# A change to a kernel

A Trainium2 kernel in raw Bass. Each change is traced through the code before it is run; then its result is given, and at the end why.

## The inputs

From the reference program:

~~~python
D_MODEL = 1024
BATCH = 1
SEQ = 256
DEPTH = 1
HEAD_DIM = 64
MOBA_HEADS = 8
MOBA_WIDTH = MOBA_HEADS * HEAD_DIM
MOBA_BLOCK = 256
MOBA_TOPK = 3
MOBA_Q_CHUNK = 16
DIFF_HEADS = 4
DIFF_QK_DIM = HEAD_DIM
DIFF_V_DIM = 2 * HEAD_DIM
DIFF_WIDTH = DIFF_HEADS * DIFF_V_DIM
MIX_WIDTH = MOBA_WIDTH + DIFF_WIDTH
IN_SPLITS = (MOBA_WIDTH, MOBA_WIDTH, MOBA_WIDTH,
             DIFF_HEADS * 2 * DIFF_QK_DIM, DIFF_HEADS * 2 * DIFF_QK_DIM, DIFF_WIDTH)
IN_COLS = sum(IN_SPLITS)
ATTN_Q_BLOCK = 128
ROPE_THETA = 10000.0
EPS = 1e-6
NEG_INF = -1e30
PEER_HEADS = 8
PEER_NKEYS = 128
PEER_EXPERTS = PEER_NKEYS * PEER_NKEYS
PEER_DK = 256
PEER_HALF = PEER_DK // 2
PEER_TOPK = 16
PEER_TOK_CHUNK = 128
MEM_LEN = 256
N_BRANCH = 3
MIX_W = D_MODEL // 2
CONV_K = 3
SB_HEADS = 8
SB_HEAD_DIM = MIX_W // SB_HEADS
SB_BLOCK = 128
RET_HEADS = 4
RET_HEAD_DIM = MIX_W // RET_HEADS
RET_CHUNK = 128
XA_HEADS = 4
XA_HEAD_DIM = D_MODEL // XA_HEADS
D_FF = 4 * D_MODEL
ROPE_BASE = 10000.0
def setup_inputs(seed=0):
    out = dict(first_inputs(seed))
    for name, value in second_inputs(seed + 1).items():
        if name != "x":
            out[name + "_2"] = value
    return out
def setup_inputs(seed=0):
    import zlib
    import numpy as np
    out = dict(_drawn_inputs(seed))
    spreads = {}
    factors = {'attn_norm': 3.49,
     'q_norm_moba': 6.968,
     'k_norm_moba': 8.0,
     'q_norm_diff': 8.0,
     'k_norm_diff': 8.0,
     'lambda_k1': 183.936,
     'lambda_q2': 7.039,
     'lambda_k2': 8.0,
     'moba_out_gain': 7.491,
     'diff_out_gain': 8.0,
     'ffn_norm': 8.0,
     'norm_mix_g_2': 3.257,
     'b_gate_2': 8.0,
     'conv_b_2': 7.764,
     'ret_norm_g_2': 8.0,
     'norm_xa_g_2': 8.0,
     'norm_mem_g_2': 8.0,
     'norm_mlp_g_2': 16.607,
     'final_g_2': 21.632,
     'lambda_q1': 64.0}
    for name, (base, spread) in spreads.items():
        noise = np.random.default_rng([zlib.crc32(name.encode()), seed]).standard_normal(out[name].shape)
        drawn = base * np.exp(spread * noise) if base else spread * noise
        out[name] = __import__('jax').numpy.asarray(drawn.astype(out[name].dtype))
    for name, factor in factors.items():
        out[name] = (out[name] * factor).astype(out[name].dtype)
    return out
~~~

## The kernel

This version passes the check below. Parts that the changes do not touch are left out, as marked.

~~~python
from contextlib import ExitStack
import numpy as np
import concourse.bass as bass
from concourse import mybir
F32 = mybir.dt.float32
F32R = mybir.dt.float32r
U32 = mybir.dt.uint32
ALU = mybir.AluOpType
ACT = mybir.ActivationFunctionType
AX = mybir.AxisListType.X
P = 128
D = 1024
KT = D // P
T = 256
TT = T // P
# ... lines 16 to 21 left out
SC = 384
PEER_H, PEER_K, NKEY = 8, 16, 128
EXPERTS = NKEY * NKEY
UNITS = TT * PEER_H
# ... lines 26 to 37 left out
MIX_AT = [MIX_TURNED + 12 + 2 * i for i in range(4)]
DIAGS = 8
# ... lines 40 to 51 left out
FIRST = {}
N_CHUNKS = 0
for _name, _n in STREAM:
    FIRST[_name] = N_CHUNKS
# ... lines 56 to 82 left out
NORMS = ["attn", "mem", "ffn", "mix", "xa", "mlp", "final"]
# ... lines 84 to 88 left out
    return sum(n for at, n in KEY_PIECES.items() if at < step)
def plan():
    order = []
    def add(key, chunk=None):
        order.append((key, chunk))
# ... lines 94 to 96 left out
    def natural(name, n_cols, kc, first):
        for n in range(n_cols):
            for t in range(TT):
                early = name in BEFORE.values() and n == n_cols - 1 and t == 0
                add((name, n, t), None if early else first + (n + 1) * kc - 1)
    def transposed(name, n, first):
        for c in range(n):
            add((name, c), first + 2 * c + 1)
# ... lines 105 to 127 left out
            add(("pv", HEAD_ORDER[step - 4]))
    for g in MIX_ORDER[:2]:
        add(("mixT", g))
    for n in range(2):
        for t in range(TT):
            early = n == 1 and t == 0
            add(("w_out", n, t), None if early else FIRST["w_out"] + (7 if n else 5))
    for g in MIX_ORDER[2:]:
# ... lines 136 to 142 stand in the diff
    for n in range(2):
        for key, chunk in values(n):
            add(key, chunk)
    for n in range(2):
        add(("xk_late", n), FIRST["xk_late"] + 2 * n + 1)
    for q in range(2):
        add(("mixh", 0, q))
# ... lines 150 to 201 left out
    for key, chunk in order:
# ... lines 203 to 209 left out
        else:
            among = key[0] in ("query", "sub", "xv", "xk_late") or key in (("mixh", 0, 0), ("mixh", 0, 1), ("in_nat", 0, 0))
            first = key[0] == "w_in" or key[:2] == ("attn", "hT")
# ... lines 213 to 250 left out
        elif name in NORMS:
# ... lines 252 to 255 left out
def build(nc, x_in, mem_in, stream, sub_keys, experts, ffn_rows, c1_in, c2_in, c3_in, fg_in, out):
    at = plan()
    with ExitStack() as ctx:
        sems = {}
        def S(name):
            if name not in sems:
                sems[name] = ctx.enter_context(nc.semaphore(name))
            return sems[name]
# ... lines 264 to 290 left out
        banks = [ctx.enter_context(nc.psum_tensor(f"bank{b}", [P, 512], F32)) for b in range(8)]
        slot_loaded = [S(f"slot_loaded{s}") for s in range(RING)]
        bank_evacuated = [S(f"bank_evacuated{b}") for b in range(8)]
        chunk_done, result_done = S("chunk_done"), S("result_done")
        def A(off, n):
            return arena[:, off:off + n]
        def con(name):
            o, n = C1[name]
            return c1[:, o:o + n]
# ... lines 300 to 308 left out
        rstd = {m: stats(TT) for m in NORMS}
# ... lines 310 to 341 left out
        queryT = A(6144, 1024).rearrange("p (h w t) -> p h w t", h=2, w=2)
        subk = A(8192, 2048).rearrange("p (j n) -> p j n", j=16)
        scores = A(10240, 4096).rearrange("p (h t w n) -> p h t w n", h=8, t=TT, w=2)
        top_s = A(14336, 32).rearrange("p (w n) -> p w n", w=2)
        top_u = A(14368, 32).bitcast(U32).rearrange("p (w n) -> p w n", w=2)
        top_f = A(14400, 32).rearrange("p (w n) -> p w n", w=2)
        pos_u = A(14432, 16).bitcast(U32)
        half_u = A(14464, 32).bitcast(U32).rearrange("p (w n) -> p w n", w=2)
        half_f = A(14496, 32).rearrange("p (w n) -> p w n", w=2)
# ... lines 351 to 353 left out
        cand = A(14592, 256)
        same = A(14848, 512)
        best_s = A(15360, 256).rearrange("p (u n) -> p u n", u=UNITS)
# ... lines 357 to 393 left out
        def open_bank(pe, key):
            bank, uses = at[key][0]
            if uses:
                pe.wait_ge(bank_evacuated[bank], uses)
            return banks[bank]
        def take(eng, key):
            (bank, _), chunk, results, _ = at[key]
            if key[0] == "y":
                eng.wait_ge(S("y_done"), 2 * key[1] + key[2] + 1)
            elif chunk is None:
                eng.wait_ge(result_done, results)
            else:
                eng.wait_ge(chunk_done, chunk + 1)
            return banks[bank]
        def evac_sem(key):
            return bank_evacuated[at[key][0][0]]
        def wait_evacuated(eng, key):
            bank, uses = at[key][0]
            eng.wait_ge(bank_evacuated[bank], uses + 1)
# ... lines 413 to 421 left out
            def mark(self, ins):
                ins.then_inc(self.sem, 1)
                self.n += 1
            def sync(self):
                if self.n:
                    self.eng.wait_ge(self.sem, self.n)
            def link(self, ins):
                self.mark(ins)
                self.sync()
# ... lines 431 to 437 left out
        seq = {m: i for i, m in enumerate(NORMS)}
# ... lines 439 to 458 left out
        def _(pe):
            def weight(c, cols):
                return w_part(w_hi_mem, c, cols), w_part(w_lo_mem, c, cols)
            def wait_weight(c):
                pe.wait_ge(S("lo_made"), c + 1)
# ... lines 464 to 467 left out
            def natural(name, kc, n, lhs, first, ready=None):
                out_t = [open_bank(pe, (name, n, t)) for t in range(TT)]
                def pair(i, t):
                    for kk in range(2):
                        k = 2 * i + kk
                        mm = product(out_t[t][:, :], [part[:, t * P:(t + 1) * P] for part in lhs(k)],
# ... lines 474 to 477 left out
                for i in range(kc - tail):
                    wait_weight(first + n * kc + i)
                    if ready:
                        ready(i)
                    for t in range(TT):
                        mm = pair(i, t)
                    mm.then_inc(chunk_done, 1)
                if tail:
                    for i in range(kc - tail, kc):
                        wait_weight(first + n * kc + i)
                        mm = pair(i, 0)
                    mm.then_inc(result_done, 1)
                    for i in range(kc - tail, kc):
                        pair(i, 1).then_inc(chunk_done, 1)
            def transposed_into(out_, c, ready, rhs):
                for k in range(KT):
                    if ready and k % 2 == 0:
                        ready(k // 2)
                    mm = product(out_, weight(c, slice(k * P, (k + 1) * P)), rhs(k), k == 0, k == KT - 1)
                mm.then_inc(chunk_done, 1)
            def transposed(name, pair, ready=None, rhs=lambda k: hT[k]):
                bank = open_bank(pe, (name, pair))
                for j in range(2):
                    c = FIRST[name] + 2 * pair + j
                    wait_weight(c)
                    transposed_into(bank[:, j * T:(j + 1) * T], c, ready if j == 0 else None, rhs)
# ... lines 504 to 506 left out
            def turn(key, parts, busy=0, ready=None):
# ... lines 508 to 511 left out
                for i, part in enumerate(parts):
                    mm = pe.transpose(bank[:, i * P:(i + 1) * P], part, ident)
                mm.then_inc(result_done, 1)
            def norm(name, src):
                four = [open_bank(pe, (name, "hT", g)) for g in range(4)]
                for t in range(TT):
# ... lines 518 to 525 left out
                    for g in range(4):
                        for i in range(2):
                            k = 2 * g + i
                            mm = pe.transpose(four[g][:, i * T + t * P:i * T + (t + 1) * P],
                                              src[:, t, k * P:(k + 1) * P], ident)
                        if t == TT - 1:
                            mm.then_inc(result_done, 1)
            def normed(name):
                return lambda g: wait_evacuated(pe, (name, "hT", g))
            def h_(k):
                return hT[k]
            def h_1(k):
# ... lines 538 to 548 left out
            def score(m, busy=0):
# ... lines 550 to 557 left out
                pe.matmul(bank[:, P:SC], qkT[q][r:r + 64, pair, P:T], qkT[k][r:r + 64, pair, 0:T],
                          start=True, stop=True).then_inc(result_done, 1)
# ... lines 560 to 563 left out
            def attend(key, probs, v, w):
# ... lines 565 to 567 left out
                pe.matmul(bank[:, w:2 * w], probs[:, 2 * P:SC], v[1], start=False, stop=True)\
                  .then_inc(result_done, 1)
# ... lines 570 to 573 left out
            def memory(piece):
# ... lines 575 to 580 left out
                mm = product(xk_banks[i // 2][:, i % 2 * T:(i % 2 + 1) * T], weight(c, slice(k * P, (k + 1) * P)),
                             hT[k], k == 0, k == KT - 1)
                if k == KT - 1:
                    mm.then_inc(chunk_done, 1)
# ... lines 585 to 610 left out
            def out_pair(i, t):
                n, g = OUT_CHUNKS[i]
                for kk in range(2):
                    k = 2 * g + kk
                    mm = product(out_banks[n, t][:, :], [part[:, t * P:(t + 1) * P] for part in hT_1[k]],
                                 weight(FIRST["w_out"] + i, slice(kk * 512, (kk + 1) * 512)),
                                 k == 4, k == 3)
                return mm
            turn_mix(0)
            out_banks = {(n, t): open_bank(pe, ("w_out", n, t)) for n in range(2) for t in range(TT)}
            keep_busy(out_banks[0, 0], 4)
            for i in range(6):
# ... lines 623 to 627 left out
                for t in range(TT):
                    mm = out_pair(i, t)
                mm.then_inc(chunk_done, 1)
            for i in range(6, 8):
                wait_weight(FIRST["w_out"] + i)
                mm = out_pair(i, 0)
            mm.then_inc(result_done, 1)
            for i in range(6, 8):
# ... lines 636 to 641 stand in the diff
                for t in range(TT):
                    for w in range(2):
                        i = 2 * t + w
                        mm = pe.matmul(bank[:, i * P:(i + 1) * P], queryT[:, h % 2, w, t * P:(t + 1) * P],
# ... lines 646 to 653 stand in the diff
                wait_weight(FIRST["xv0"] + i)
                for tile in range(TT):
                    for kk in range(2):
                        k = 2 * (i % 4) + kk
                        mm = product(xv_banks[tile][:, :], [part[:, tile * P:(tile + 1) * P] for part in hT[k]],
                                     weight(FIRST["xv0"] + i, slice(kk * 512, (kk + 1) * 512)), k == 0, k == KT - 1)
                mm.then_inc(chunk_done, 1)
# ... lines 661 to 664 left out
            def first_columns(i, t, out_):
                wait_weight(FIRST["in_nat"] + i)
                wait_evacuated(pe, ("mixh", t, i // 2))
                for kk in range(2):
                    k = 2 * i + kk
                    mm = product(out_[:, :], [part[:, t * P:(t + 1) * P] for part in hT[k]],
                                 weight(FIRST["in_nat"] + i, slice(kk * 512, (kk + 1) * 512)), k == 0, k == KT - 1)
                return mm
            for t in range(TT):
                y_banks = [open_bank(pe, ("y", t, half)) for half in range(2)]
                if t == 0:
                    keep_busy(y_banks[0], 22)
                n_tile = PEER_H * PEER_K
                for i in range(n_tile):
                    slot = t * n_tile + i
                    if slot in (CHUNK_AT[-12], CHUNK_AT[-8]):
                        xv_banks = [open_bank(pe, ("xv", int(slot == CHUNK_AT[-8]), tile)) for tile in range(TT)]
                    if slot in CHUNK_AT:
# ... lines 683 to 692 left out
                        else:
                            if j == 0:
                                q_bank = open_bank(pe, ("query", h))
                            wait_weight(FIRST["query"] + 2 * h + j)
# ... lines 697 to 702 left out
                    if slot in MIX_AT:
                        if slot == MIX_AT[0]:
                            first_bank = open_bank(pe, ("in_nat", 0, 0))
                        mm = first_columns(MIX_AT.index(slot), 0, first_bank)
                        if slot == MIX_AT[-1]:
                            mm.then_inc(result_done, 1)
                    pe.wait_ge(S("diag_made"), slot + 1)
                    for half in range(2):
                        mm = pe.matmul(y_banks[half][:, :], diag[:, slot % DIAGS, :],
                                       rows_buf[BUFFER[slot]][:, D + 512 * half:D + 512 * half + 512],
                                       start=(i == 0), stop=(i == n_tile - 1))
                        if i == n_tile - 1:
                            mm.then_inc(S("y_done"), 1)
                    if i < n_tile - 1:
                        mm.then_inc(S("slot_used"), 1)
# ... lines 718 to 720 left out
            for i in range(4):
                first_columns(i, 1, first_bank).then_inc(chunk_done, 1)
# ... lines 723 to 734 left out
            def score_T(key, kT_, qT_):
                bank = open_bank(pe, key)
                pe.matmul(bank[:, 0:T], kT_[:, 0:P], qT_, start=True, stop=True)
                pe.matmul(bank[:, T:SC], kT_[:, P:T], qT_[:, P:T], start=True, stop=True)\
                  .then_inc(result_done, 1)
# ... lines 740 to 757 left out
            for h in range(8):
# ... lines 759 to 764 left out
                pe.matmul(bank[:, T:SC], tri, ebuf[:, h, T:SC], start=True, stop=True).then_inc(result_done, 1)
            for c in range(6, 12):
                transposed("in_gate", c)
            for q in range(2):
                bank = open_bank(pe, ("so", q))
                for i in range(4):
# ... lines 771 to 776 left out
                    mm = pe.matmul(o[:, 64:128], a[:, T:SC], v[1], start=False, stop=True)
                mm.then_inc(result_done, 1)
# ... lines 779 to 786 left out
            for n in range(3):
# ... lines 788 to 790 left out
                for c in range(2):
                    for half in range(2):
# ... lines 793 to 795 left out
                        for dd in range(2):
                            for k in range(4):
                                mm = product(bank[:, dd * T:(dd + 1) * T],
                                             weight(ch, slice(k * 256 + dd * P, k * 256 + (dd + 1) * P)),
                                             (brT[n][:, 0, k, :], brT[n][:, 1, k, :]), k == 0, k == 3)
                        mm.then_inc(chunk_done, 1)
# ... lines 802 to 809 left out
            for h in range(4):
                bank = open_bank(pe, ("xs", h))
                for t in range(TT):
                    for kk in range(2):
                        mm = pe.matmul(bank[:, t * T:(t + 1) * T], xqT[:, 2 * h + kk, t * P:(t + 1) * P],
                                       mkT[:, 2 * h + kk, :], start=(kk == 0), stop=(kk == 1))
                mm.then_inc(result_done, 1)
            for step in range(5):
# ... lines 818 to 825 left out
                for dd in range(2):
                    for m in range(2):
                        mm = pe.matmul(bank[:, dd * T:(dd + 1) * T],
# ... lines 829 to 840 left out
        def _(act):
            own = Own(act, "act_own")
            made = [0]
            def hi_parts(last):
                while made[0] <= min(last, N_CHUNKS - 1):
                    c = made[0]
                    act.wait_ge(slot_loaded[c % RING], 16 * (c // RING + 1))
                    if c >= RING:
                        act.wait_ge(chunk_done, c - RING + 1)
# ... lines 850 to 852 left out
            def hi_before(key):
                last = at[key][3]
                ahead = last + RING - 1 if last >= 0 else 1
                hi_parts(min(ahead, FIRST["query"] + 2 * AHEAD_HEADS - 1) if key[0] in ("query", "sub") else ahead)
            def copy_out(key, dst, scale=1.0, n=512, last=True, src=None):
                hi_before(key)
                bank = take(act, key)
                ins = nc.scalar.activation(dst, bank[:, 0:n] if src is None else src(bank), ACT.Copy, scale=scale)
                if last:
                    ins.then_inc(evac_sem(key), 1)
            def split_hi(key, dsts, gains=None):
                hi_before(key)
                bank = take(act, key)
                for i, dst in enumerate(dsts):
                    ins = nc.scalar.activation(dst[0], bank[:, i * T:(i + 1) * T], ACT.Copy,
                                               scale=1.0 if gains is None else gains[i])
# ... lines 869 to 889 left out
            def sub_out(h):
                hi_before(("sub", h))
                act.wait_ge(S("rstd"), 2 * seq["ffn"] + TT)
                bank = take(act, ("sub", h))
                for t in range(TT):
                    ins = nc.scalar.activation(scores[:, h, t, :, :], bank[:, 256 * t:256 * t + 256], ACT.Copy,
                                               scale=rstd["ffn"][:, t:t + 1])
                ins.then_inc(evac_sem(("sub", h)), 1)
            def norm_out(name, gcol):
                for g in range(4):
                    ks = (2 * g, 2 * g + 1)
# ... lines 901 to 905 left out
            for n in range(6):
                for t in range(TT):
# ... lines 908 to 912 left out
                    else:
                        act.wait_ge(S("rstd"), 2 * seq["attn"] + t + 1)
                        copy_out(("w_in", n, t), proj1[n][:, t, :], rstd["attn"][:, t:t + 1])
                if n < 4:
                    hi_parts(FIRST["w_in"] + 4 * n + 3 + RING)
                    act.wait_ge(S("head_means"), n + 1)
                    nc.scalar.activation(head_root[n], head_mean[n], ACT.Sqrt, scale=0.25).then_inc(S("head_roots"), 1)
# ... lines 920 to 922 left out
                if n == 4:
                    for t in range(TT):
                        act.wait_ge(S("rstd"), 2 * seq["mem"] + t + 1)
# ... lines 926 to 933 left out
            def exps(m):
                wait_evacuated(act, ("score", m))
                nc.scalar.activation(pm[:, m, 0:P], pm[:, m, 0:P], ACT.Exp, bias=nmax[:, 2 * m:2 * m + 1],
                                     scale=-1.0, accum_out=psums[:, 2 * m:2 * m + 1])
                nc.scalar.activation(pm[:, m, P:SC], pm[:, m, P:SC], ACT.Exp, bias=nmax[:, 2 * m + 1:2 * m + 2],
                                     scale=-1.0, accum_out=psums[:, 2 * m + 1:2 * m + 2]).then_inc(S("exps"), 1)
# ... lines 940 to 950 left out
            def mix_hi(g):
                ks = (2 * g, 2 * g + 1)
                split_hi(("mixT", g), [hT_1[k] for k in ks], [ghead[:, k:k + 1] for k in ks])
            for step in range(13):
# ... lines 955 to 966 left out
                if step >= 1:
                    u = HEAD_ORDER[step - 1]
                    if u not in TURNED_BY_DVE:
                        copy_out(("pT", u), pT[:, u, :], n=SC)
# ... lines 971 to 979 left out
            act.dma_start(subk, sub_keys).then_inc(S("subk_loaded"), 16)
            act.dma_start(gain_rows, ffn_rows).then_inc(S("gain_loaded"), 16)
            hi_parts(LAST["w_out"])
            sumsq("ffn", xs, xn, (0,))
            norm_out("ffn", con("g_ffn"))
            sumsq("ffn", xs, xn, (1,))
            def gate_exps(u):
                act.wait_ge(S("gate_args"), u + 1)
                nc.scalar.activation(gates[:, 16 * u:16 * u + 16], best_s[:, u, :], ACT.Exp,
                                     bias=neg_best[:, u:u + 1], accum_out=gsum[:, u:u + 1])\
                  .then_inc(S("gate_exps"), 1)
            def weigh(slot, count=BATCH):
# ... lines 992 to 994 left out
                act.wait_ge(S("gates_ready"), slot // PEER_K + 1)
                for i in range(slot, slot + count):
                    own.mark(nc.scalar.activation(w_slot[:, i % 16:i % 16 + 1], gelus[:, i % 16:i % 16 + 1],
                                                  ACT.Copy, scale=gates[:, i:i + 1]))
                own.sync()
                for i in range(slot, slot + count):
                    if i >= DIAGS:
                        used_by(act, i - DIAGS)
                    nc.scalar.activation(diag[:, i % DIAGS, :], ident, ACT.Copy,
# ... lines 1004 to 1020 stand in the diff
                    bank = take(act, ("mixh", t, q))
                    for i in range(4):
                        k = 4 * q + i
                        ins = nc.scalar.activation(hT_hi[:, k, t * P:(t + 1) * P], bank[:, i * P:(i + 1) * P], ACT.Copy,
                                                   scale=con("g_mix")[:, k:k + 1])
# ... lines 1026 to 1031 stand in the diff
                        hi_parts(FIRST["query"] + 2 * AHEAD_HEADS + HI_AT[slot])
                    if slot - 2 in CHUNK_AT[1:2 * (PEER_H - AHEAD_HEADS):2]:
                        query_out(AHEAD_HEADS + CHUNK_AT.index(slot - 2) // 2)
                    if slot - 2 in SUB_AT:
                        sub_out(SUB_AT[slot - 2])
                    if slot == CHUNK_AT[-9] + 3:
                        park(values(0), "xv", 0)
                    if slot == CHUNK_AT[-5] + 3:
# ... lines 1040 to 1047 left out
                    if k == 15 and u + 2 < UNITS:
                        gate_exps(u + 2)
# ... lines 1050 to 1055 left out
            for a, first, w in c3_parts:
                act.dma_start(A(a, w), c3_in[:, first:first + w]).then_inc(S("c3_loaded"), 16)
            mix_half_hi(1)
            for n in range(5):
                for t in range(TT):
                    copy_out(("in_nat", n, t), nat2[n][:, t, :])
            for c in range(4):
                copy_out(("in_sqk", c), sqkT[:, c // 2, 2 * (c % 2):2 * (c % 2) + 2, :])
# ... lines 1064 to 1074 left out
            def sigmoid_gate(c):
# ... lines 1076 to 1081 left out
                ins.then_inc(evac_sem(("in_gate", c)), 1)
# ... lines 1083 to 1097 left out
            for g in range(2):
                ks = (2 * g, 2 * g + 1)
# ... lines 1100 to 1110 left out
            for h in range(4):
# ... lines 1112 to 1118 left out
                ins.then_inc(evac_sem(("xs", h)), 1)
# ... lines 1120 to 1128 left out
            for c in range(16):
# ... lines 1130 to 1134 left out
                nc.scalar.activation(hid_hl[:, 0, 2 * c:2 * c + 2, :],
                                     relu[c % 4].rearrange("p (j t) -> p j t", j=2), ACT.Square)\
                  .then_inc(evac_sem(("mlp_up", c)), 1)
            sumsq("final", xs, xn2)
        @block.gpsimd
        def _(pool):
            own = Own(pool, "pool_own")
            def rsqrt(dst, src, inv_n, done):
                own.link(nc.gpsimd.tensor_scalar(dst, src, inv_n, EPS, ALU.mult, ALU.add))
                w = dst.shape[1]
                nc.gpsimd.tensor_tensor(dst, dst, minus_half[:, 0:w], ALU.pow).then_inc(done, 1)
            def norm_tile(name, t):
                pool.wait_ge(S("sumsq"), sums_before(name, t))
                dst, first = rstd[name][:, t:t + 1], ss[name][:, 0, t:t + 1]
# ... lines 1149 to 1153 left out
                nc.gpsimd.tensor_tensor(dst, dst, minus_half[:, 0:1], ALU.pow).then_inc(S("rstd"), 1)
# ... lines 1155 to 1187 left out
            norm_tile("ffn", 0)
            lo_parts(LAST["w_out"] + 3)
            norm_tile("ffn", 1)
# ... lines 1191 to 1222 left out
        def _(dve):
            own = Own(dve, "dve_own")
            v = nc.vector
            def split_lo(key, dsts, gains=None):
                bank = take(dve, key)
                dve.wait_ge(S("split_hi"), split_at[key])
                for i, dst in enumerate(dsts):
                    b = bank[:, i * T:(i + 1) * T]
                    if gains is None:
                        ins = v.tensor_tensor(dst[1], b, dst[0].bitcast(F32), ALU.subtract)
                    else:
                        ins = v.scalar_tensor_tensor(dst[1], b, gains[i], dst[0].bitcast(F32), ALU.mult, ALU.subtract)
# ... lines 1235 to 1239 left out
            def norm_low(name, gcol):
                for g in range(4):
                    ks = (2 * g, 2 * g + 1)
                    split_lo((name, "hT", g), [hT_of[name][k] for k in ks], [gcol[:, k:k + 1] for k in ks])
            def add(key, t, cols):
                bank = take(dve, key)
                if key[0] == "mlp_down":
                    v.scalar_tensor_tensor(xs[:, t, cols], bank[:, :], hidden_scale[:, t:t + 1], xs[:, t, cols],
                                           ALU.mult, ALU.add).then_inc(evac_sem(key), 1)
                    return
                v.tensor_tensor(xs[:, t, cols], xs[:, t, cols], bank[:, :], ALU.add).then_inc(evac_sem(key), 1)
            def add_and_scale(name, finish):
                keys = {(cols.start // 512, t): (key, t, cols) for key, t, cols in nat_keys(ADDED[name])}
                for i, part in enumerate(HALVES[name]):
                    add(*keys[part])
                    if finish and all(p in HALVES[name][:i + 1] for p in ((0, part[1]), (1, part[1]))):
                        for n in range(2):
                            wait_evacuated(dve, keys[n, part[1]][0])
# ... lines 1258 to 1292 left out
            for g in range(4):
# ... lines 1294 to 1302 left out
                for t in range(TT):
# ... lines 1304 to 1312 left out
                    v.tensor_tensor(o2[:, :, :, 32:64], qt[:, :, :, 0:32],
                                    sg[:, :, 32:64].unsqueeze(1).to_broadcast([P, nh, w, 32]), ALU.mult)\
                     .then_inc(evac_sem(("w_in", g, t)), 1)
# ... lines 1316 to 1327 left out
                for t in range(TT):
                    ins = v.tensor_tensor(proj1[g][:, t, :].rearrange("p (h n) -> p h n", n=64),
# ... lines 1330 to 1343 left out
            def mix_lo(g):
                ks = (2 * g, 2 * g + 1)
                split_lo(("mixT", g), [hT_1[k] for k in ks], [ghead[:, k:k + 1] for k in ks])
            for step in range(12 + 3):
                if step < 12:
                    for m in maps_of(HEAD_ORDER[step]):
                        bank = take(dve, ("score", m))
                        for t, cols in ((0, slice(0, P)), (1, slice(P, SC))):
                            ins = v.tensor_tensor_reduce(out=pm[:, m, cols], in0=bank[:, cols], in1=mask[:, cols],
                                                         scale=-0.125, scalar=3.0e38, op0=ALU.add, op1=ALU.min,
                                                         accum_out=nmax[:, 2 * m + t:2 * m + t + 1])
                        ins.then_inc(evac_sem(("score", m)), 1)
                if 1 <= step < 13:
# ... lines 1357 to 1361 left out
                    if u >= 8:
                        own.link(v.scalar_tensor_tensor(prec[:, 2 * a + 2:2 * a + 4], prec[:, 2 * a + 2:2 * a + 4],
                                                        lam[:, 5:6], psums[:, 2 * a:2 * a + 2], ALU.mult, ALU.mult))
                        for t, cols in ((0, slice(0, P)), (1, slice(P, SC))):
                            ins = v.scalar_tensor_tensor(pm[:, a, cols], pm[:, a + 1, cols],
# ... lines 1367 to 1371 left out
                if 2 <= step < 14 and HEAD_ORDER[step - 2] in TURNED_BY_DVE:
                    u = HEAD_ORDER[step - 2]
                    bank = take(dve, ("pT", u))
                    v.tensor_copy(pT[:, u, :], bank[:, 0:SC]).then_inc(evac_sem(("pT", u)), 1)
# ... lines 1376 to 1380 left out
                if step == 13:
                    dve.wait_ge(S("att_rstd"), 1)
                    v.tensor_tensor(a1, a1, r1.unsqueeze(3).to_broadcast([P, 2, 4, 128]), ALU.mult)\
                     .then_inc(S("att_normed"), 1)
                if step >= 3:
                    u = HEAD_ORDER[step - 3]
                    bank = take(dve, ("pv", u))
                    a, w = maps_of(u)[0], 64 if u < 8 else P
                    o = u * 64 if u < 8 else 512 + (u - 8) * P
                    v.tensor_tensor(att[:, :, o:o + w], tiles(bank[:, 0:2 * w]),
                                    prec[:, 2 * a:2 * a + 2].unsqueeze(2).to_broadcast([P, 2, w]), ALU.mult)\
                     .then_inc(evac_sem(("pv", u)), 1)
# ... lines 1393 to 1399 left out
            v.tensor_tensor(a0, a0, r0.unsqueeze(3).to_broadcast([P, 2, 8, 64]), ALU.mult)\
# ... lines 1401 to 1403 left out
            add_and_scale("ffn", None)
            norm_low("ffn", con("g_ffn"))
            def top16(vals, best, idx):
                own.link(v.max(best[:, 0:8], vals))
                own.mark(v.max_index(idx[:, 0:8], best[:, 0:8], vals))
                own.sync()
                own.link(v.match_replace(vals, best[:, 0:8], vals, -3.0e38))
                own.link(v.max(best[:, 8:16], vals))
                own.mark(v.max_index(idx[:, 8:16], best[:, 8:16], vals))
            def pairs(u):
                own.mark(v.tensor_copy(top_f, top_u))
# ... lines 1415 to 1439 stand in the diff
            def gate_arg(u):
                v.tensor_scalar(neg_best[:, u:u + 1], best_s[:, u, 0:1], -1.0, None, ALU.mult)\
                 .then_inc(S("gate_args"), 1)
# ... lines 1443 to 1462 stand in the diff
                    pairs(u)
                    top16(cand, best_s[:, u, :], pos_u)
                    own.sync()
                    gate_arg(u)
                else:
                    experts_of(u, 0, PEER_K, "experts_ready")
            def finish_gates(u):
                dve.wait_ge(S("gate_exps"), u + 1)
# ... lines 1471 to 1473 left out
            def dot(slot):
                b = BUFFER[slot]
                dve.wait_ge(S(f"rows_landed{b}"), 16 * USES[slot])
                v.tensor_tensor_reduce(out=rows_buf[b][:, 0:D], in0=xn[:, slot // (PEER_H * PEER_K), :], in1=rows_buf[b][:, 0:D],
                                       scale=1.0, scalar=0.0, op0=ALU.mult, op1=ALU.add,
# ... lines 1479 to 1483 left out
            def mix_scale(t):
                for n in range(2):
                    wait_evacuated(dve, mix[n, t][0])
                scaled("mix", t, xs, xn)
            dve.wait_ge(S("gain_loaded"), 16)
            def normed_rows(t):
                dve.wait_ge(S("rstd"), 2 * seq["ffn"] + t + 1)
# ... lines 1491 to 1499 stand in the diff
                    bank = take(dve, key)
                    dve.wait_ge(S("split_hi"), split_at[key])
                    for i in range(4):
                        k = 4 * q + i
                        ins = v.scalar_tensor_tensor(hT_lo[:, k, t * P:(t + 1) * P], bank[:, i * P:(i + 1) * P],
                                                     con("g_mix")[:, k:k + 1],
                                                     hT_hi[:, k, t * P:(t + 1) * P].bitcast(F32), ALU.mult, ALU.subtract)
                    ins.then_inc(evac_sem(key), 1)
            for u in range(UNITS):
                for k in range(PEER_K):
                    slot = u * PEER_K + k
                    if slot == MIX_TURNED + 8:
                        mix_half_lo(0)
                    if k in PARTS_AT and u + 2 < UNITS:
                        select(u + 2, PARTS_AT.index(k))
                    if k == 8 and u == PEER_H:
                        mix_add(0)
                    if k == 10 and u == PEER_H + 1:
                        mix_scale(0)
                    if slot == 3 * PEER_K:
# ... lines 1520 to 1525 stand in the diff
            mix_add(1)
            mix_scale(1)
            mix_half_lo(1)
            dve.wait_ge(S("c3_loaded"), 16 * len(c3_parts))
            cos = o_c3["cos"].rearrange("p (t n) -> p t n", t=TT)
            sin = o_c3["sin"].rearrange("p (t n) -> p t n", t=TT)
            for w, (src, dst) in enumerate(((rq, rqr), (rk, rkr))):
# ... lines 1533 to 1537 left out
                own.mark(v.tensor_tensor(d_, s_, cos.unsqueeze(2).to_broadcast([P, 2, 4, 128]), ALU.mult))
                for a, b in ((0, 64), (64, 0)):
                    own.mark(v.tensor_tensor(u_[:, :, :, a:a + 64], s_[:, :, :, b:b + 64],
                                             sin[:, :, a:a + 64].unsqueeze(2).to_broadcast([P, 2, 4, 64]), ALU.mult))
# ... lines 1542 to 1544 left out
            for h in range(8):
                bank = take(dve, ("z", h))
                v.scalar_tensor_tensor(z2[:, h, :], bank[:, 0:SC], 0.125, o_c3["mask"], ALU.mult, ALU.add)\
                 .then_inc(evac_sem(("z", h)), 1)
# ... lines 1549 to 1559 left out
            for h in range(4):
                bank = take(dve, ("rs", h))
                v.tensor_tensor(sT[:, h, :], bank[:, 0:SC], o_c3["decay"][:, h * SC:(h + 1) * SC], ALU.mult)\
                 .then_inc(evac_sem(("rs", h)), 1)
# ... lines 1564 to 1588 left out
            for h in range(8):
                bank = take(dve, ("cum", h))
                v.tensor_tensor(z2[:, h, :], z2[:, h, :], bank[:, 0:SC], ALU.subtract).then_inc(evac_sem(("cum", h)), 1)
# ... lines 1592 to 1605 left out
            for g in range(2):
                ks = (2 * g, 2 * g + 1)
# ... lines 1608 to 1612 left out
            for n in range(3):
                for c in range(2):
                    for half in range(2):
# ... lines 1616 to 1620 left out
                        if n == 0:
                            wait_evacuated(dve, ("in_gate", (n * KT + k) // 2))
                            v.tensor_tensor(merge[:, k:k + 2, :], bank[:, :].rearrange("p (k t) -> p k t", k=2), g2,
                                            ALU.mult).then_inc(evac_sem(key), 1)
                        else:
                            wait_evacuated(dve, ("in_gate", (n * KT + k) // 2))
                            wait_evacuated(dve, ("branch", n - 1, c, half))
                            v.tensor_tensor(g2, bank[:, :].rearrange("p (k t) -> p k t", k=2), g2,
                                            ALU.mult).then_inc(evac_sem(key), 1)
# ... lines 1630 to 1638 left out
            dve.wait_ge(S("rstd"), 2 * seq["xa"] + TT)
# ... lines 1640 to 1661 left out
            dve.wait_ge(S("rstd"), 2 * seq["mlp"] + TT)
            own.link(v.tensor_tensor(hidden_scale, rstd["mlp"], rstd["mlp"], ALU.mult))
            def to_output(t):
                dve.wait_ge(S("rstd"), 2 * seq["final"] + t + 1)
# ... lines 1666 to 1738 left out
        np.eye(P, dtype=f), rows(np.arange(16, dtype=f)), columns(a["attn_norm"]), columns(a["ffn_norm"]),
# ... lines 1740 to 1763 left out
~~~

## The check

Each version is built for the chip and then run in the instruction-level simulator with its race detector on. The run must end, and the outputs must be finite and agree with the reference within bounds. A version can fail by a data race, a semaphore race, a deadlock, NaN or inf, wrong values, a read of memory that it has not written, or a refusal by the build. The simulator fills memory that was never written with NaN and refuses most reads of bytes that still belong to an earlier tile.

## Change 1, to the kernel above

~~~diff
--- before.py
+++ after.py
@@ -136,7 +136,8 @@
         add(("mixT", g))
     norm("ffn")
     for kind, h in QUERY_ORDER:
-        add((kind, h), FIRST["query"] + 2 * h + 1 if kind == "query" else None)
+        for key in [(kind, h)] if h else [(kind, h, w) for w in range(2)]:
+            add(key, (FIRST["query"] + (2 * h + 1 if h else key[2])) if kind == "query" else None)
     for h in range(AHEAD_HEADS, PEER_H):
         add(("query", h), FIRST["query"] + 2 * h + 1)
         add(("sub", h))
@@ -636,6 +637,19 @@
                 out_pair(i, 1).then_inc(chunk_done, 1)
             norm("ffn", xs)
             pe.wait_ge(S("subk_loaded"), 16)
+            def first_query():
+                for w in range(2):
+                    bank = open_bank(pe, ("query", 0, w))
+                    wait_weight(FIRST["query"] + w)
+                    transposed_into(bank[:, 0:T], FIRST["query"] + w, normed("ffn") if w == 0 else None, h_1)
+            def first_sub_scores():
+                for w in range(2):
+                    wait_evacuated(pe, ("query", 0, w))
+                    bank = open_bank(pe, ("sub", 0, w))
+                    for t in range(TT):
+                        mm = pe.matmul(bank[:, t * P:(t + 1) * P], queryT[:, 0, w, t * P:(t + 1) * P],
+                                       subk[:, w, :], start=True, stop=True)
+                    mm.then_inc(result_done, 1)
             def sub_scores(h):
                 wait_evacuated(pe, ("query", h))
                 bank = open_bank(pe, ("sub", h))
@@ -646,8 +660,10 @@
                                        subk[:, 2 * h + w, :], start=True, stop=True)
                 mm.then_inc(result_done, 1)
             for kind, h in QUERY_ORDER:
-                if kind == "query":
-                    transposed("query", h, normed("ffn") if h == 0 else None, h_1)
+                if h == 0:
+                    (first_query if kind == "query" else first_sub_scores)()
+                elif kind == "query":
+                    transposed("query", h, None, h_1)
                 else:
                     sub_scores(h)
             def value_chunk(i, xv_banks):
@@ -1004,17 +1020,29 @@
                                          scale=w_slot[:, i % 16:i % 16 + 1]).then_inc(S("diag_made"), 1)
             def query_out(h):
                 if h >= 2:
-                    wait_evacuated(act, ("sub", h - 2))
+                    wait_evacuated(act, ("sub", h - 2) if h > 2 else ("sub", 0, 1))
                 copy_out(("query", h), queryT[:, h % 2, :, :])
+            def first_query_out():
+                for w in range(2):
+                    copy_out(("query", 0, w), queryT[:, 0, w, :], n=T)
+            def first_sub_out():
+                act.wait_ge(S("rstd"), 2 * seq["ffn"] + TT)
+                for t in range(TT):
+                    for w in range(2):
+                        hi_before(("sub", 0, w))
+                        bank = take(act, ("sub", 0, w))
+                        nc.scalar.activation(scores[:, 0, t, w, :], bank[:, t * P:(t + 1) * P], ACT.Copy,
+                                             scale=rstd["ffn"][:, t:t + 1])                          .then_inc(evac_sem(("sub", 0, w)) if t else S("first_scores"), 1)
             for kind, h in QUERY_ORDER:
-                if kind == "query":
+                if h == 0:
+                    (first_query_out if kind == "query" else first_sub_out)()
+                elif kind == "query":
                     query_out(h)
                 else:
                     sub_out(h)
-                if (kind, h) == ("sub", 2):
+                if (kind, h) == ("query", 2):
                     gate_exps(0)
             hi_parts(FIRST["query"] + 2 * AHEAD_HEADS + 1)
-            gate_exps(1)
             def mix_half_hi(t):
                 for q in range(2):
                     hi_before(("mixh", t, q))
@@ -1026,6 +1054,8 @@
                     ins.then_inc(S("split_hi"), 1)
             for first, count in BATCHES:
                 weigh(first, count)
+                if first == 4:
+                    gate_exps(1)
                 for slot in range(first, first + count):
                     u, k = slot // PEER_K, slot % PEER_K
                     if slot in HI_AT:
@@ -1415,25 +1445,26 @@
                 own.link(v.tensor_tensor(cand.rearrange("p (a b) -> p a b", a=16),
                                          top_s[:, 0, :].unsqueeze(2).to_broadcast([P, 16, 16]),
                                          top_s[:, 1, :].unsqueeze(1).to_broadcast([P, 16, 16]), ALU.add))
-            def experts_of(u, first, n, done):
+            def experts_of(u, first, n, done, of=PEER_K):
                 ks = slice(first, first + n)
-                own.mark(v.tensor_scalar(half_u[:, 0, ks], pos_u[:, ks], 4, None, ALU.logical_shift_right))
-                own.mark(v.tensor_scalar(half_u[:, 1, ks], pos_u[:, ks], 15, None, ALU.bitwise_and))
+                own.mark(v.tensor_scalar(half_u[:, 0, ks], pos_u[:, ks], of.bit_length() - 1, None,
+                                         ALU.logical_shift_right))
+                own.mark(v.tensor_scalar(half_u[:, 1, ks], pos_u[:, ks], of - 1, None, ALU.bitwise_and))
                 own.sync()
                 own.link(v.tensor_copy(half_f[:, :, ks], half_u[:, :, ks]))
                 for w in range(2):
-                    own.mark(v.tensor_tensor(same[:, 256 * w:256 * w + 16 * n].rearrange("p (k a) -> p k a", k=n),
-                                             half_f[:, w, ks].unsqueeze(2).to_broadcast([P, n, 16]),
-                                             con("iota")[:, 0:16].unsqueeze(1).to_broadcast([P, n, 16]),
+                    own.mark(v.tensor_tensor(same[:, 256 * w:256 * w + of * n].rearrange("p (k a) -> p k a", k=n),
+                                             half_f[:, w, ks].unsqueeze(2).to_broadcast([P, n, of]),
+                                             con("iota")[:, 0:of].unsqueeze(1).to_broadcast([P, n, of]),
                                              ALU.is_equal))
                 own.sync()
                 for w in range(2):
-                    eq = same[:, 256 * w:256 * w + 16 * n].rearrange("p (k a) -> p k a", k=n)
-                    own.mark(v.tensor_tensor(eq, eq, top_f[:, w, :].unsqueeze(1).to_broadcast([P, n, 16]),
+                    eq = same[:, 256 * w:256 * w + of * n].rearrange("p (k a) -> p k a", k=n)
+                    own.mark(v.tensor_tensor(eq, eq, top_f[:, w, 0:of].unsqueeze(1).to_broadcast([P, n, of]),
                                              ALU.mult))
                 own.sync()
                 own.link(v.tensor_reduce(slot_i[:, :, ks],
-                                         same.rearrange("p (w k a) -> p w k a", w=2, a=16)[:, :, 0:n, :],
+                                         same.rearrange("p (w k a) -> p w k a", w=2, a=of)[:, :, 0:n, :],
                                          AX, ALU.add))
                 v.scalar_tensor_tensor(expert_u[:, 16 * u + first:16 * u + first + n], slot_i[:, 0, ks], float(NKEY),
                                        slot_i[:, 1, ks], ALU.mult, ALU.add).then_inc(S(done), 1)
@@ -1443,20 +1474,37 @@
             def select(u, part):
                 t, h = u // PEER_H, u % PEER_H
                 own.sync()
-                if part < 2:
-                    if part == 0:
+                if u == 0 and part < 2:
+                    dve.wait_ge(S("first_scores"), part + 1)
+                    own.link(v.max(top_s[:, part, 0:8], scores[:, 0, 0, part, :]))
+                    own.mark(v.max_index(top_u[:, part, 0:8], top_s[:, part, 0:8], scores[:, 0, 0, part, :]))
+                elif part < 2:
+                    if h == 0:
+                        wait_evacuated(dve, ("sub", 0, part))
+                    elif part == 0:
                         wait_evacuated(dve, ("sub", h))
                     top16(scores[:, h, t, part, :], top_s[:, part, :], top_u[:, part, :])
                 elif u == 0 and part == 2:
+                    own.mark(v.tensor_copy(top_f[:, :, 0:8], top_u[:, :, 0:8]))
+                    few = cand[:, 0:64]
+                    own.link(v.tensor_tensor(few.rearrange("p (a b) -> p a b", a=8),
+                                             top_s[:, 0, 0:8].unsqueeze(2).to_broadcast([P, 8, 8]),
+                                             top_s[:, 1, 0:8].unsqueeze(1).to_broadcast([P, 8, 8]), ALU.add))
+                    own.link(v.max(best_s[:, u, 0:8], few))
+                    own.link(v.max_index(pos_u[:, 0:8], best_s[:, u, 0:8], few))
+                    experts_of(u, 0, 8, "first_experts", 8)
+                elif u == 0:
+                    for w in range(2):
+                        vals = scores[:, 0, 0, w, :]
+                        own.link(v.match_replace(vals, top_s[:, w, 0:8], vals, -3.0e38))
+                        own.link(v.max(top_s[:, w, 8:16], vals))
+                        own.mark(v.max_index(top_u[:, w, 8:16], top_s[:, w, 8:16], vals))
+                    own.sync()
+                    dve.wait_ge(S("first_experts"), 1)
                     pairs(u)
-                    own.link(v.max(best_s[:, u, 0:8], cand))
-                    own.link(v.max_index(pos_u[:, 0:8], best_s[:, u, 0:8], cand))
-                    experts_of(u, 0, 8, "first_experts")
-                elif u == 0:
                     own.link(v.match_replace(cand, best_s[:, u, 0:8], cand, -3.0e38))
                     own.link(v.max(best_s[:, u, 8:16], cand))
                     own.link(v.max_index(pos_u[:, 8:16], best_s[:, u, 8:16], cand))
-                    dve.wait_ge(S("first_experts"), 1)
                     experts_of(u, 8, 8, "experts_ready")
                     gate_arg(u)
                 elif part == 2:
@@ -1491,9 +1539,8 @@
                 own.link(v.scalar_tensor_tensor(xn[:, t, :], xs[:, t, :], rstd["ffn"][:, t:t + 1], gain_rows,
                                                 ALU.mult, ALU.mult))
             normed_rows(0)
-            for u in range(2):
-                for part in range(4):
-                    select(u, part)
+            for part in range(4):
+                select(0, part)
             def mix_half_lo(t):
                 for q in range(2):
                     key = ("mixh", t, q)
@@ -1520,6 +1567,8 @@
                         normed_rows(1)
                     if slot == 2:
                         finish_gates(0)
+                    if 1 <= slot <= 4:
+                        select(1, slot - 1)
                     if k == (13 if u == 0 else 3) and u + 1 < UNITS:
                         finish_gates(u + 1)
                     dot(slot)
~~~

### Trace

1. The diff, in order.
   - `plan`: head 0 becomes `("query",0,w)` and `("sub",0,w)`, four keys for two.
   - PE: `first_query` and `first_sub_scores` use half banks, `chunk_done` and `result_done`. The order loop dispatches on `h == 0`.
   - Act: `first_query_out`, `first_sub_out` and a new semaphore `first_scores`. `query_out(2)` waits on `("sub",0,1)`. `gate_exps(0)` moves to `("query",2)`, and `gate_exps(1)` moves after the batch with `first == 4`.
   - DVE: `experts_of` gains `of`. `select` for u=0 ranks 8 per half first and the rest in part 3. `select(1, …)` moves to slots 1..4.

2. Counts on PE. `plan` gives the queries chunks FIRST+0 and FIRST+1. `first_query` calls `transposed_into` for each w, and each call ends in one `chunk_done` increment. `take` waits for `chunk + 1`, so each half waits for exactly its own chunk. The two sub keys have chunk None, and `mm.then_inc(result_done, 1)` stands inside the w loop, giving two increments for two keys. The open order is query w0, query w1, sub w0, sub w1, as in `plan`. The counts agree.

3. Operands. Query w fills `bank[:, 0:256]`. `copy_out(..., n=T)` copies 256 columns into `queryT[:, 0, w, :]`, also 256. Sub w writes `bank[:, 0:128]` and `bank[:, 128:256]`, and Act reads those columns. The stationary slice is `subk[:, w, :]`, which is index 2·0+w of the old form. Each matmul stays inside one 2 KiB bank. The `hT` evacuations are awaited at w=0 through `normed("ffn")`, so w=1 on the same queue follows them.

4. Could PE and Act block each other? Act copies (t0,w0), (t0,w1), (t1,w0), (t1,w1) and frees a sub bank only at t=1. PE must open the bank of `("sub",0,1)` before (t0,w1) can run. A shared bank for the two sub keys would be a cycle. The keys are adjacent in the order and the allocator is left out, so the printed lines show no sharing. `hi_before` on each key reaches c = last+RING-1, whose wait is `chunk_done >= last`, covering chunks before the last one. That demands nothing later than the key itself.

5. Reuse of `queryT[:,0]`. `query_out(2)` overwrites it after `("sub",0,1)` is evacuated. That evacuation follows `take` on both sub keys, whose `result_done` counts come from the matmuls that read both halves. Matmuls complete in program order, as the Trainium skill's TensorE page states. The overwrite is closed.

6. `first_scores`. The t=0 copies increment it for w=0 and w=1, and t=1 increments the bank semaphore. DVE part 0 waits for 1 and part 1 for 2. ScalarE is a strict FIFO, so value 1 means w=0. Later `match_replace` writes only `scores[:,0,0,w,:]`, while Act's remaining copies write `scores[:,0,1,w,:]`. These are disjoint. For u=8, h=0 and part w waits on `("sub",0,w)`, incremented by the (t1,w) copy it reads.

7. Is an 8 by 8 table enough for the first eight? A pair (i,j), counted from 0 in descending lists, is beaten by (i+1)(j+1)-1 pairs. The top eight need (i+1)(j+1) <= 8, so i,j <= 7. Its index is 8i+j. With `of=8`, `bit_length()-1` is 3 and the mask is 7; with 16 they are 4 and 15. `same` takes columns 256w..256w+63, and the reduce view with a=8 gives k=32 and a w stride of 256, of which 0:8 is read. All of it was written.

8. Part 3 for u=0. The halves' first eight are replaced, ranks 8..15 are found into `top_s`/`top_u`, and `own.sync()` comes before `pairs`. `pairs` rebuilds all 256 sums by the same additions, so `best_s[0:8]` matches in `match_replace`. Positions 8..15 come from the 16-wide table and are decoded with the default 16. `top_f` and `cand` have been read by linked or synced instructions before rewriting. The final expert instruction signals `first_experts`, whose wait now precedes `pairs`, hence also the second `slot_i` write. Exact ties could alter a choice, but the drawn data give no reason to expect them.

9. Same-engine reads after writes. The Vector page warns that DRAIN is not a visibility fence. In part 0, `max` is linked before `max_index`. In part 2 the `top_f` copy is marked, and later `own.link` calls wait for the total count n, which includes it. Both `max_index` results are synced by the next `select` or before `pairs`. No new read lacks a wait.

10. `gate_exps(0)` needs `gate_args` 1 from `select(0,3)`, which needs only sub 0 and earlier state. Act has finished sub 0 by `("query",2)`, because `query_out(2)` waits on it. DVE never waits for sub 1 before `gate_arg(0)`. No cycle appears.

11. `gate_exps(1)` comes after `weigh(4, count)`. DVE sets `gate_args` 2 in `select(1,2)` at slot 3. `finish_gates(1)` stands at slot 13 and needs `gate_exps` 2. A batch of 4 needs dots 4..7, all before slot 13, and `finish_gates(0)` at slot 2. Diag slots 4..7 need no reuse wait, since DIAGS is 8. `BATCHES` is left out; a batch starting at 4 is required, and nothing printed contradicts it. `gate_exps(2)` follows at k=15, keeping the order.

12. The moved selects against `select(u+2, …)`. At slots 1..4 unit 1 uses `top_s`, `top_u`, `cand` and `pos_u`. A `PARTS_AT` entry at 3 or less would interleave unit 2 with them. At 4, part 0 of unit 2 rewrites, of these, only `top_s`/`top_u`, while part 3 of unit 1 reads `top_f` and `pos_u`. `PARTS_AT` is left out. Gathers for unit 1 need `experts_ready` 2, set at slot 4 after dots 0..3 only, which need unit 0 rows. The `first_experts` and `experts_ready` 1 signals precede them.

13. Weighing. The riskiest new access is the reading of `scores[:,0,0,part,:]` before the bank is released, and `dve.wait_ge(S("first_scores"), part + 1)` closes it. The residue is in unseen values: `BATCHES`, `PARTS_AT` and bank rotation. The printed lines support a forecast that the version passes.

Verdict before the run: it passes the check (chance of passing: 80 in 100).

### Result

The version passed the check. It also gave the right result on a Trainium2 chip.

## Why change 1 passed

A near version failed with a data race:

~~~text
PsumBankConflict: PSUM bank conflict (core 0): Activation READ(bank1) and the earlier PE WRITE(bank1) both use PSUM bank 1, partitions 0-31, and nothing orders them: the earlier instruction is PE instruction #740 and engine Activation is only synchronized with PE instructions through #721.
Prior Instruction I-1071 :  PE Matmult out=[dt.float32@bank1_set+256:[[512, 128], [1, 256]]] in=[dt.float32r@first_hT_60_set+1536:[[4096, 128], [1, 256]], dt.float32r@w_hi_50_set+1808:[[4224, 128], [1, 128]]] start_tensor_calc=False stop_tensor_calc=False tile_size=(128, 128) tile_position=(0, 0) 
[cut]
~~~

From that version to this one (the hunks that bear on the fault; one other is left out):

~~~diff
--- before.py
+++ after.py
@@ -137,5 +137,6 @@
     norm("ffn")
     for kind, h in QUERY_ORDER:
-        add((kind, h), FIRST["query"] + 2 * h + 1 if kind == "query" else None)
+        for key in [(kind, h)] if h else [(kind, h, w) for w in range(2)]:
+            add(key, (FIRST["query"] + (2 * h + 1 if h else key[2])) if kind == "query" else None)
     for h in range(AHEAD_HEADS, PEER_H):
         add(("query", h), FIRST["query"] + 2 * h + 1)
@@ -637,18 +638,17 @@
             norm("ffn", xs)
             pe.wait_ge(S("subk_loaded"), 16)
+            def first_query():
+                for w in range(2):
+                    bank = open_bank(pe, ("query", 0, w))
+                    wait_weight(FIRST["query"] + w)
+                    transposed_into(bank[:, 0:T], FIRST["query"] + w, normed("ffn") if w == 0 else None, h_1)
             def first_sub_scores():
-                bank = open_bank(pe, ("sub", 0))
                 for w in range(2):
-                    if w == 0:
-                        pe.wait_ge(S("first_query"), 1)
-                    else:
-                        wait_evacuated(pe, ("query", 0))
+                    wait_evacuated(pe, ("query", 0, w))
+                    bank = open_bank(pe, ("sub", 0, w))
                     for t in range(TT):
-                        i = 2 * t + w
-                        mm = pe.matmul(bank[:, i * P:(i + 1) * P], queryT[:, 0, w, t * P:(t + 1) * P],
+                        mm = pe.matmul(bank[:, t * P:(t + 1) * P], queryT[:, 0, w, t * P:(t + 1) * P],
                                        subk[:, w, :], start=True, stop=True)
-                        if t == 0:
-                            mm.then_inc(S("first_sub"), 1)
-                mm.then_inc(result_done, 1)
+                    mm.then_inc(result_done, 1)
             def sub_scores(h):
                 wait_evacuated(pe, ("query", h))
@@ -661,8 +661,8 @@
                 mm.then_inc(result_done, 1)
             for kind, h in QUERY_ORDER:
-                if kind == "query":
-                    transposed("query", h, normed("ffn") if h == 0 else None, h_1)
-                elif h == 0:
-                    first_sub_scores()
+                if h == 0:
+                    (first_query if kind == "query" else first_sub_scores)()
+                elif kind == "query":
+                    transposed("query", h, None, h_1)
                 else:
                     sub_scores(h)
@@ -1021,24 +1021,17 @@
             def query_out(h):
                 if h >= 2:
-                    wait_evacuated(act, ("sub", h - 2))
+                    wait_evacuated(act, ("sub", h - 2) if h > 2 else ("sub", 0, 1))
                 copy_out(("query", h), queryT[:, h % 2, :, :])
             def first_query_out():
-                hi_before(("query", 0))
-                bank = banks[at["query", 0][0][0]]
                 for w in range(2):
-                    act.wait_ge(chunk_done, FIRST["query"] + w + 1)
-                    nc.scalar.activation(queryT[:, 0, w, :], bank[:, w * T:(w + 1) * T], ACT.Copy)\
-                      .then_inc(S("first_query") if w == 0 else evac_sem(("query", 0)), 1)
+                    copy_out(("query", 0, w), queryT[:, 0, w, :], n=T)
             def first_sub_out():
-                hi_before(("sub", 0))
                 act.wait_ge(S("rstd"), 2 * seq["ffn"] + TT)
-                bank = banks[at["sub", 0][0][0]]
-                for w in range(2):
-                    act.wait_ge(S("first_sub"), w + 1)
-                    nc.scalar.activation(scores[:, 0, 0, w, :], bank[:, w * P:(w + 1) * P], ACT.Copy,
-                                         scale=rstd["ffn"][:, 0:1]).then_inc(S("first_scores"), 1)
-                take(act, ("sub", 0))
-                nc.scalar.activation(scores[:, 0, 1, :, :], bank[:, 2 * P:4 * P], ACT.Copy,
-                                     scale=rstd["ffn"][:, 1:2]).then_inc(evac_sem(("sub", 0)), 1)
+                for t in range(TT):
+                    for w in range(2):
+                        hi_before(("sub", 0, w))
+                        bank = take(act, ("sub", 0, w))
+                        nc.scalar.activation(scores[:, 0, t, w, :], bank[:, t * P:(t + 1) * P], ACT.Copy,
+                                             scale=rstd["ffn"][:, t:t + 1])                          .then_inc(evac_sem(("sub", 0, w)) if t else S("first_scores"), 1)
             for kind, h in QUERY_ORDER:
                 if h == 0:
~~~

The likeliest break was in overlapping head 0's two halves: Act drains one while PE computes the next. The version gives each half its own key. PE runs `bank = open_bank(pe, ("query", 0, w))`, and Act's `take` waits for that half's own chunk. If the left-out allocator gave both keys one bank, `open_bank` would make PE wait for the evacuation.

The near version kept one bank. `transposed` put both halves in it, and Act read half 0 after `act.wait_ge(chunk_done, FIRST["query"] + w + 1)`, which says nothing about half 1. The message fits: the PE write is at `bank1_set+256`, 256 columns from `first_hT` and `w_hi`, that is `bank[:, j * T:(j + 1) * T]` with j = 1. Act was synchronized only through #721, against write #740. The reader is likely the w = 0 copy in `first_query_out`; its line is cut.

The deciding rule is in the message and in the Trainium skill's PSUM page: two engines collide per bank and 32-partition quadrant, disjoint columns included. The near `first_sub_scores` had the same shape: `first_sub` fired while PE still wrote that bank (not run). Here each `("sub", 0, w)` is taken only after its last matmul's `result_done`.

The trace in hindsight. Step 2 came nearest: each half waits for exactly its own chunk. The trace never asked whether PE writes half 1 in the bank Act reads for half 0. Step 4 treated sharing only as a possible deadlock, and step 13 ranked the `scores` read as riskiest.

Step 3 is false in "The stationary slice is `subk[:, w, :]`": `subk` is the third argument, the moving operand; `queryT` is stationary.

Steps 4, 11 and 12 rested on the left-out allocator, `BATCHES` and `PARTS_AT`. The pass settles for this build that the two sub keys cause no deadlock, that `gate_exps(1)` is issued, and that unit 1's moved selection is not spoiled by unit 2's.

To carry over. When a result is split so that one engine drains its first part while PE still produces the next, check that the parts lie in different PSUM banks or that the bank is reopened behind an evacuation wait; disjoint columns of one bank and quadrant are not enough.
